# A change to a kernel

A Trainium2 kernel in raw Bass. Each change is traced through the code before it is run; then its result is given, and at the end why.

## The inputs

From the reference program:

~~~python
D_MODEL = 1024
BATCH = 1
SEQ = 1024
DEPTH = 1
MLA_HEADS = 8
MLA_NOPE = 64
MLA_ROPE = 32
MLA_V = 64
MLA_QK = MLA_NOPE + MLA_ROPE
MLA_Q_RANK = 256
MLA_KV_RANK = 128
RET_HEADS = 4
RET_DK = 64
RET_DV = 128
CHUNK = 128
Q_BLOCK = 128
D_FF = 4 * D_MODEL
ROPE_BASE = 10000.0
EPS = 1e-5
MLA_WIDTH = MLA_HEADS * MLA_V
RET_WIDTH = RET_HEADS * RET_DV
MIX_WIDTH = MLA_WIDTH + RET_WIDTH
ALPHA = (2.0 * DEPTH) ** 0.25
BETA = (8.0 * DEPTH) ** -0.25
IN_SPLITS = (MLA_Q_RANK, MLA_KV_RANK, MLA_ROPE,
             RET_HEADS * RET_DK, RET_HEADS * RET_DK, RET_WIDTH, RET_WIDTH)
IN_WIDTH = sum(IN_SPLITS)
IN_OFFSETS = tuple(int(v) for v in np.cumsum(IN_SPLITS)[:-1])
DEPTH_2 = 2
GRID_W = 64
CTX_LEN = 256
EPS_2 = 1e-6
A_WIDTH = D_MODEL // 2
A_CONV_W = 31
B_GROUPS = 4
B_WIDTH = D_MODEL // 2
B_GROUP_DIM = B_WIDTH // B_GROUPS
C_WIDTH = D_MODEL // 2
C_CONV_W = 3
HEAD_DIM = 64
N_Q_HEADS = (D_MODEL // 2) // HEAD_DIM
N_KV_HEADS = max(N_Q_HEADS // 4, 1)
WINDOW = 128
def setup_inputs(seed=0):
    out = dict(first_inputs(seed))
    for name, value in second_inputs(seed + 1).items():
        if name != "x":
            out[name + "_2"] = value
    return out
def setup_inputs(seed=0):
    import zlib
    import numpy as np
    out = dict(_drawn_inputs(seed))
    spreads = {}
    factors = {'ln_in_b': 2.671,
     'b_ada': 5.873,
     'mla_q_norm': 8.0,
     'w_uq': 7.744,
     'mla_kv_norm': 8.0,
     'ret_gn_g': 8.0,
     'ret_gn_b': 8.0,
     'ln1_b': 2.723,
     'ln2_b': 2.805,
     'ctx_2': 44.679,
     'c_ctx_2': 3.06,
     'e_norm_2': 8.0,
     'e_b_mod_2': 5.225,
     'e_a_conv_b_2': 8.0,
     'e_a_ln_g_2': 8.0,
     'e_a_ln_b_2': 8.0,
     'e_a_pw_b_2': 8.0,
     'o_norm_2': 7.707,
     'o_b_mod_2': 3.638,
     'o_sink_2': 8.0,
     'final_norm_2': 24.638}
    for name, (base, spread) in spreads.items():
        noise = np.random.default_rng([zlib.crc32(name.encode()), seed]).standard_normal(out[name].shape)
        drawn = base * np.exp(spread * noise) if base else spread * noise
        out[name] = __import__('jax').numpy.asarray(drawn.astype(out[name].dtype))
    for name, factor in factors.items():
        out[name] = (out[name] * factor).astype(out[name].dtype)
    return out
~~~

## The kernel

This version passes the check below. Parts that the changes do not touch are left out, as marked.

~~~python
from contextlib import ExitStack
import concourse.bass as bass
import numpy as np
from concourse import mybir
F32 = mybir.dt.float32
F32R = mybir.dt.float32r
BF16 = mybir.dt.bfloat16
I32 = mybir.dt.int32
ALU = mybir.AluOpType
ACT = mybir.ActivationFunctionType
AX = mybir.AxisListType
P = 128
D = 1024
KT = D // P
# ... lines 15 to 21 stand in the diff
N_Q, HEAD = 8, 64
GRID_W = 64
CONV_W = 31
PAD = CONV_W // 2
EPS_1, EPS_2 = 1e-5, 1e-6
ALPHA = 2.0 ** 0.25
IN_KR = 320
# ... lines 29 to 39 left out
VEC, _at = {}, 0
for _name, _n in VEC_PARTS:
    VEC[_name] = _at
    _at += _n
N_VEC = _at
def shape_constants():
# ... lines 46 to 93 left out
    for length in (SEQ, CTX):
        tiles = []
        for parity in range(2):
            for m in range(length // 2 // P):
                l = 2 * (m * P + np.arange(P)) + parity
                a = 2 * np.pi * (np.outer(l, np.arange(length // 2)) % length) / length
                tiles.append(np.concatenate([np.cos(a), np.sin(a)], 1))
        out[f"dft_{length}"] = np.concatenate(tiles).astype(np.float32)
    return out
def mask_constants():
    q, k = np.arange(P)[:, None], np.arange(P)[None, :]
    return np.concatenate([np.eye(P), np.where(k > q, NEG, 0.0), np.where(k < q, NEG, 0.0)], 1).astype(np.float32)
# ... lines 106 to 112 stand in the diff
        current = [0]
        def S(name):
            mine = named.setdefault(current[0], {})
            if name not in mine:
                mine[name] = banks_of_signals[current[0] % 2][len(mine)]
            return mine[name]
        def whole(name):
            return ctx.enter_context(nc.semaphore(name))
# ... lines 121 to 124 left out
        X = at("X", [P, KT, SEQ], F32, 0)
        RAW = [at(f"RAW{s}", [P, KT, P], F32, 32 * kb + 4 * kb * s) for s in range(2)]
        WH = [at(f"WH{s}", [P, KT, P], F32R, 40 * kb + 4 * kb * s) for s in range(2)]
        WL = [at(f"WL{s}", [P, KT, P], F32R, 48 * kb + 4 * kb * s) for s in range(2)]
        small = [56 * kb]
        def keep(name, shape, dt):
            n = int(np.prod(shape[1:])) * (2 if dt == BF16 else 4)
            t = at(name, shape, dt, small[0])
            small[0] += (n + 31) // 32 * 32
            return t
        IDENT = keep("IDENT", [P, P], F32)
        ONES = keep("ONES", [P, P], F32)
        MASKS = keep("MASKS", [P, 3 * P], BF16)
        V = keep("V", [P, N_VEC], F32)
        MODA = keep("MODA", [P, 48], F32)
        MODE = keep("MODE", [P, 24, 2], F32)
        MODO = keep("MODO", [P, 24, 2], F32)
        CACT = keep("CACT", [P, 8], F32)
        C2ACT = keep("C2ACT", [P, 8, 2], F32)
        GS = keep("GS", [P, 2, 8, 2], F32)
        KC = keep("KC", [P, CTX], F32)
        VC = keep("VC", [P, 2, P], F32)
        BNS = keep("BNS", [P, 8, 4, 6], F32)
# ... lines 148 to 153 stand in the diff
        def Z(name, shape, dt, offset_kb):
            return at(name, shape, dt, z0 + int(offset_kb * kb))
        HH = Z("HH", [P, KT, SEQ], F32R, 80)
        HL = Z("HL", [P, KT, SEQ], F32R, 112)
        T32 = [Z(f"T32_{s}", [P, SEQ], F32, 72 + 4 * s) for s in range(2)]
        G = [ctx.enter_context(nc.psum_tensor(f"G{s}", [P, 1024], F32)) for s in range(2)]
        M = [ctx.enter_context(nc.psum_tensor(f"M{s}", [P, 1024], F32)) for s in range(2)]
        raw_loaded = [whole(f"raw_loaded{s}") for s in range(2)]
        raw_used = [whole(f"raw_used{s}") for s in range(2)]
        w_split = [whole(f"w_split{s}") for s in range(2)]
        unit_done = [whole(f"unit_done{s}") for s in range(2)]
        unit_freed = [whole(f"unit_freed{s}") for s in range(2)]
        left = {k: whole(f"stages_left_by_{k}") for k in ("act", "pe", "dve")}
        w_high = whole("w_high")
        split_begun = whole("split_begun")
        q_half = whole("q_half")
        moved = whole("moved")
        def vec(name, i=0, n=1):
            return V[:, VEC[name] + i:VEC[name] + i + n]
        stages = []
        count = {"raw": 0, "unit": 0, "dma": 0}
        def stage(name, progs, raw=None, units=0, dmas=(), per_unit=1):
            n_raw = sum(2 * n for n, _ in raw or [])
            stages.append(dict(name=name, progs=progs, raw=raw or [], r0=count["raw"], u0=count["unit"],
                               units=units, per_unit=per_unit, dmas=list(dmas), dma_end=count["dma"] + 16 * len(dmas)))
            count["raw"] += n_raw
            count["unit"] += units
            count["dma"] += 16 * len(dmas)
        def info(name):
            return next(s for s in stages if s["name"] == name)
        def cols(w, c0):
            return lambda s, i: w[:, bass.ds(c0 + i * 256 + s * P, P)].rearrange("(k p) n -> p k n", p=P)
        def load_unit(sp, r2, s, src, view):
            need(sp, raw_used[s], r2)
            sp.dma_start(view, src).then_inc(raw_loaded[s], 16)
        def split_unit(pool, s, r2, u2):
            pool.wait_ge(raw_loaded[s], r2 * 16 + 16)
            need(pool, unit_done[s], u2)
            pool.sem_inc(split_begun, 1)
            pool.tensor_scalar(WH[s][:], RAW[s][:], 1.0, 0.0, ALU.mult, ALU.add).then_inc(w_high, 1)
            pool.wait_ge(w_high, u2 * 2 + s + 1)
            need(pool, w_split[s], u2)
            pool.tensor_tensor(WL[s][:], RAW[s][:], WH[s][:].bitcast(F32), ALU.subtract).then_inc(w_split[s], 1)
            pool.wait_ge(w_split[s], u2 + 1)
            pool.sem_inc(raw_used[s], 1)
# ... lines 199 to 201 left out
        def gemm_unit(pe, s, u2, T, acts, order=range(KT), ready=None):
            hi, lo = acts
# ... lines 204 to 216 left out
        def lead_in(name, T, signal, tiles=range(KT), freed=None):
            def first_unit(pe):
                ready = {k: (S(signal), i + 1) for i, k in enumerate(tiles)}
                if freed:
                    pe.wait_ge(S(freed[0]), freed[1])
                gemm_unit(pe, 0, info(name)["u0"] // 2, T, (HH, HL),
                          [k for k in range(KT) if k not in ready] + list(tiles), ready)
            return first_unit
        def gemm_pairs(pe, u0, n_pairs, T, acts, after=None, led=False):
# ... lines 226 to 232 left out
        def turns(eng, n, body):
            body(0)
            if n > 1:
                with eng.Fori(1, n) as i:
                    body(i)
        def need(eng, signal, value):
            if not isinstance(value, int) or value > 0:
                eng.wait_ge(signal, value)
        def unit_ready(eng, U):
            eng.wait_ge(unit_done[U % 2], U // 2 + 1)
        MP = Z("MP", [P, KT, P], F32, 72)
        MS = [Z(f"MS{s}", [P, 2, P], F32, 76 + s) for s in range(2)]
        def mod_begin(dve):
            dve.sem_inc(S("mod_rows"), 1)
            for s in range(2):
                dve.sem_inc(S(f"mod_read{s}"), 1)
# ... lines 249 to 260 left out
        def mod_sum(pe, s, n, width):
            pe.wait_ge(S(f"mod_part{s}"), n + 1)
            pe.wait_ge(S(f"mod_read{s}"), n + 1)
            for c in range(width):
                m = pe.matmul(M[s][:, c:c + 1], MS[s][:, c, :], ONES[:, 0:1], start=True, stop=True)
            m.then_inc(S(f"mod_sum{s}"), 1)
        def mod_add(dve, s, n, dst, bias):
            dve.wait_ge(S(f"mod_sum{s}"), n + 1)
            dve.tensor_scalar(dst, M[s][:, 0:dst.shape[-1]], bias, None, ALU.add).then_inc(S(f"mod_read{s}"), 1)
# ... lines 270 to 285 left out
        def h_act(act, tag, ready, T, src, scale, shift, hh=None):
            for f in range(KT):
                act.wait_ge(ready, f + 1)
                if f >= 2:
                    act.wait_ge(S(tag + "_lo"), f - 1)
                act.activation(T32[f % 2][:, :T], src(f), ACT.Identity, bias=shift(f),
                               scale=scale(f)).then_inc(S(tag + "_t32"), 1)
                act.wait_ge(S(tag + "_t32"), f + 1)
                act.activation(HH[:, f, :T], T32[f % 2][:, :T], ACT.Copy).then_inc(S(tag + "_hi"), 1)
        def h_low(dve, tag, f, T):
            dve.wait_ge(S(tag + "_hi"), f + 1)
            dve.tensor_tensor(HL[:, f, :T], T32[f % 2][:, :T], HH[:, f, :T].bitcast(F32),
                              ALU.subtract).then_inc(S(tag + "_lo"), 1)
# ... lines 299 to 338 left out
            dve.tensor_tensor(MODA[:, 0:16], G[0][:, 0:16], vec("b_ada", 0, 16), ALU.add).then_inc(S("mod_in"), 1)
# ... lines 340 to 349 left out
            dve.tensor_tensor(MODA[:, 16:24], G[1][:, 0:8], vec("b_ada", 16, 8), ALU.add).then_inc(S("mod_in"), 1)
# ... lines 351 to 661 left out
        VH = [Z(f"VH{s}", [P, NT, MLA_V], F32, 48 + 2 * s) for s in range(2)]
# ... lines 663 to 667 left out
        SCALE_M = MLA_QK ** -0.5
        causal, before = MASKS[:, P:2 * P], MASKS[:, 2 * P:3 * P]
        identb = MASKS[:, 0:P]
        PARTS = [("q", 0), ("q", 1), ("swap", 0), ("k", 0), ("swap", 1), ("k", 1), ("v", 0)]
        N_PARTS = len(PARTS)
        PART = M[1][:, 512:1024]
        MNEG, MSUM, MRDEN, MMAX = [Z(n, [P, 2, NT], F32, 95.5 + 0.0625 * j)
# ... lines 675 to 836 left out
        def turn_stage(tag, att, tile0, gate=None, tmp=None):
# ... lines 838 to 859 left out
            def act_(act):
                for j in range(4):
                    act.wait_ge(S(tag + "_out"), j + 1)
                    act.activation(HH[:, tile0 + j, :], tmp[j % 2][:], ACT.Copy).then_inc(S(tag + "_hi"), 1)
# ... lines 864 to 869 left out
        NSQ = [Z(f"NSQ{s}", [P, SEQ], F32, 4 * s) for s in range(2)]
        NR = Z("NR", [P, SEQ], F32, 8)
        def out_stage(name, w, T, X_, gate, led, squares, first_ada=None):
            along = first_ada is not None
            def gather(dve, f):
                src = [NSQ[i % 2][:, :T] if squares else X_[:, i, :T] for i in range(KT)]
                if squares:
                    dve.wait_ge(S(name + "_sq"), f + 1)
                else:
                    U = info(name)["u0"] + f
# ... lines 880 to 886 left out
            def dve_(dve):
# ... lines 888 to 901 left out
            def act_(act):
                u0 = info(name)["u0"]
                for f in range(KT if squares else 0):
                    act.wait_ge(unit_freed[(u0 + f) % 2], (u0 + f) // 2 + 1)
                    if f >= 2:
                        act.wait_ge(S(name + "_acc"), max(f - 2, 1))
                    act.activation(NSQ[f % 2][:, :T], X_[:, f, :T], ACT.Square).then_inc(S(name + "_sq"), 1)
            def pe_(pe):
                gemm_pairs(pe, info(name)["u0"], 4, T, (HH, HL), led=True,
                           after=late_sum if along else None)
                if along:
                    mod_sum(pe, 1, 3, 1)
            def sp_(sp, r0):
                with_ada(sp, r0, KT, lambda j: w[:, j * P:(j + 1) * P].rearrange("(k p) n -> p k n", p=P), first_ada)
            progs = dict(lead=lead_in(name, T, *led), pe=pe_, dve=dve_, act=act_)
            if along:
# ... lines 918 to 925 stand in the diff
            for k in range(len(tiles)):
                if ready:
                    pe.wait_ge(ready, k + 1)
                for n in range(nt):
                    m = pe.matmul(dst[:, n * w:(n + 1) * w], ONES[:], tiles[k][:, n * w:(n + 1) * w],
                                  start=(k == 0), stop=(k == len(tiles) - 1))
# ... lines 932 to 934 left out
        def norm_stage(tag, X_, T, mean, eps, finish_dve, finish_act, n_tiles=KT, sq=NSQ, r=NR, gathered=False,
                       dmas=()):
            tiles = [X_[:, f, :T] for f in range(n_tiles)]
            width = n_tiles * P
            squares = mean or not gathered
            def pe_(pe):
                if mean:
                    ones_sum(pe, M[0], T, [r] if gathered else tiles).then_inc(S(tag + "_mean"), 1)
                if squares:
                    ones_sum(pe, M[1], T, [sq[k % 2] for k in range(n_tiles)], ready=S(tag + "_sq"),
                             used=S(tag + "_squ")).then_inc(S(tag + "_var"), 1)
                else:
                    ones_sum(pe, M[1], T, [r]).then_inc(S(tag + "_var"), 1)
            def dve_(dve):
                if mean:
                    dve.wait_ge(S(tag + "_mean"), 1)
                    for f in range(n_tiles):
                        dve.scalar_tensor_tensor(out=tiles[f], in0=M[0][:, :T], scalar=-1.0 / width, in1=tiles[f],
                                                 op0=ALU.mult, op1=ALU.add).then_inc(S(tag + "_c"), 1)
                dve.wait_ge(S(tag + "_sd"), 1)
                dve.reciprocal(r[:, :T], r[:, :T]).then_inc(S(tag + "_r"), 1)
                dve.wait_ge(S(tag + "_r"), 1)
                finish_dve(dve, tag, r)
            def act_(act):
                for f in range(n_tiles if squares else 0):
                    if mean:
                        act.wait_ge(S(tag + "_c"), f + 1)
                    if f >= 2:
                        act.wait_ge(S(tag + "_squ"), f - 1)
                    act.activation(sq[f % 2][:, :T], tiles[f], ACT.Square).then_inc(S(tag + "_sq"), 1)
                act.wait_ge(S(tag + "_var"), 1)
                act.activation(r[:, :T], M[1][:, :T], ACT.Sqrt, bias=vec(eps), scale=1.0 / width)\
# ... lines 967 to 1099 stand in the diff
            def dve_(dve, tag, r):
                for f in range(KT + 1):
                    if f < KT:
                        if f >= 2:
                            dve.wait_ge(S(tag + "_t32"), f - 1)
                        dve.tensor_tensor(XN[f % 2][:], X_[:, f, :T], r[:, :T], ALU.mult).then_inc(S(tag + "_xn"), 1)
                    if f:
                        h_low(dve, tag, f - 1, T)
            def act_(act, tag):
                h_act(act, tag, S(tag + "_xn"), T, lambda f: XN[f % 2][:], lambda f: GS[:, layer, f, c:c + 1],
                      lambda f: mod[:, f, c:c + 1])
# ... lines 1111 to 1114 left out
        def even_layer(tag, X_, T, c, r_known=None):
            rms_h(tag + "n", X_, T, 0, c, gathered=False, r_known=r_known)
            w = T + 2 * PAD
            U = Z(tag + "U", [P, 4, w], F32, 0)
            GA = Z(tag + "GA", [P, 4, T], F32, 17)
            VB = Z(tag + "VB", [P, 4, T], F32, 33)
            GB = Z(tag + "GB", [P, 4, T], F32, 49)
# ... lines 1122 to 1126 left out
            def conv(dve, a, b):
                for q in range(a, b):
                    j, k = divmod(q, CONV_W)
                    src, wk = U[:, j, k:k + T], V[:, VEC["conv_w"] + j * CONV_W + k:VEC["conv_w"] + j * CONV_W + k + 1]
# ... lines 1131 to 1182 left out
            FW = Z(tag + "FW", [P, 4, P], F32, 96)
            DFTD = Z(tag + "DFTD", [P, 256], F32, 98)
# ... lines 1185 to 1288 left out
            stage(fn, dict(act=fo_act, pe=fo_pe, dve=fo_dve, sp_free=fo_sp), raw=[(n_tok // 2, None)],
                  dmas=[(FW[:], A["e_b_fw"].rearrange("g d e -> d g e")), (DFTD[:], A["dft_d"])])
            def ln_dve(dve, t_, r):
                for j in range(4):
                    dve.tensor_tensor(U[:, j, 0:T], U[:, j, 0:T], r[:, :T], ALU.mult).then_inc(S(t_ + "_xn"), 1)
            def ln_act(act, t_):
                for j in range(4):
                    act.wait_ge(S(t_ + "_xn"), j + 1)
                    act.activation(U[:, j, 0:T], U[:, j, 0:T], ACT.Silu, bias=vec("a_ln_b", j),
                                   scale=vec("a_ln_g", j)).then_inc(S(t_ + "_s"), 1)
# ... lines 1299 to 1302 left out
            def pw_pe(pe):
                r0 = info(pn)["r0"]
                for j in range(4):
# ... lines 1306 to 1312 left out
                    m.then_inc(raw_used[j % 2], 1)
            def pw_dve(dve):
                r0 = info(pn)["r0"]
                for j in range(4):
                    dve.wait_ge(raw_used[j % 2], (r0 + j) // 2 + 1)
                    dve.scalar_tensor_tensor(out=GA[:, j, :], in0=G[j % 2][:, :T], scalar=vec("pw_b", j),
                                             in1=GA[:, j, :], op0=ALU.add, op1=ALU.mult).then_inc(S(pn + "_g"), 1)
                    dve.wait_ge(S(pn + "_hi"), j + 1)
                    dve.tensor_tensor(HL[:, j, :T], GA[:, j, :], HH[:, j, :T].bitcast(F32),
                                      ALU.subtract).then_inc(S(pn + "_lo"), 1)
            def pw_act(act):
                for j in range(4):
                    act.wait_ge(S(pn + "_g"), j + 1)
                    act.activation(HH[:, j, :T], GA[:, j, :], ACT.Copy).then_inc(S(pn + "_hi"), 1)
            def pw_sp(sp, r0):
                for j in range(4):
                    load_unit(sp, (r0 + j) // 2, j % 2,
                              A["e_a_pw_w"][:, j * P:(j + 1) * P].rearrange("(k p) n -> p k n", p=P),
                              RAW[j % 2][:, 0:4, :])
            stage(pn, dict(act=pw_act, pe=pw_pe, dve=pw_dve, sp_free=pw_sp), raw=[(2, None)])
            out_stage(tag + "out", A["e_w_out"], T, X_, lambda f: MODE[:, 16 + f, c:c + 1],
                      (pn + "_lo", range(4), (pn + "_g", 3)), squares=True)
# ... lines 1335 to 1341 stand in the diff
                for f in range(2 * q, 2 * q + 2):
                    for t in range(2):
                        m = pe.transpose(M[q % 2][:, 256 * (f % 2) + t * P:256 * (f % 2) + (t + 1) * P],
                                         CT[:, t, f * P:(f + 1) * P], IDENT[:])
                m.then_inc(S("cin_tr"), 1)
        def cin_dve(dve):
            for q in range(4):
# ... lines 1349 to 1351 left out
        def cin_act(act):
            act.wait_ge(S("er_sum"), 1)
            act.activation(ER[:], G[0][:], ACT.Sqrt, bias=vec("eps2"), scale=1.0 / D).then_inc(S("er_sd"), 1)
# ... lines 1355 to 1378 left out
        SX = Z("SX", [P, 4, SEQ + 2], F32, 0)
        CB = Z("CB", [P, 4, SEQ], F32, 16.25)
        OQ = Z("OQ", [P, 4, SEQ], F32, 32.25)
        OK = Z("OK", [P, SEQ], F32, 48.25)
        OV = Z("OV", [P, SEQ], F32, 52.25)
# ... lines 1384 to 1389 left out
        def odd_act(act):
            u0 = info("odd")["u0"]
            for j in range(26):
                kind = odd_units[j][0]
# ... lines 1394 to 1451 left out
        WC, WS = Z("WC", [P, SEQ], F32, 96), Z("WS", [P, SEQ], F32, 100)
        OTMP = Z("OTMP", [P, SEQ], F32, 104)
        SWAPW = Z("SWAPW", [P, P], F32, 108)
# ... lines 1455 to 1484 left out
            def low(j):
                src, hi, lo = split_parts(j)
                dve.wait_ge(S("oj_hi"), j + 1)
                dve.tensor_tensor(lo, src, hi[:].bitcast(F32), ALU.subtract).then_inc(S("oj_lo"), 1)
# ... lines 1489 to 1536 left out
        WNEG, WSUM, WSINK, WRDEN = [Z(n, [P, 2, N_Q], F32, 106 + 0.0625 * i)
# ... lines 1538 to 1540 left out
        SCALE_W = HEAD ** -0.5
# ... lines 1542 to 1762 left out
        "ln1_g": tiles(g["ln1_g"]), "ln1_b": tiles(g["ln1_b"]), "ln2_g": tiles(g["ln2_g"]),
        "ln2_b": tiles(g["ln2_b"]), "e_norm": tiles(g["e_norm_2"]), "o_norm": tiles(g["o_norm_2"]),
        "b_ada": tiles(g["b_ada"]), "e_b": tiles(g["e_b_mod_2"]),
        "o_b": tiles(g["o_b_mod_2"]), "q_norm": tiles(g["mla_q_norm"]), "kv_norm": tiles(g["mla_kv_norm"]),
# ... lines 1767 to 1795 left out
~~~

## The check

Each version is built for the chip and then run in the instruction-level simulator with its race detector on. The run must end, and the outputs must be finite and agree with the reference within bounds. A version can fail by a data race, a semaphore race, a deadlock, NaN or inf, wrong values, a read of memory that it has not written, or a refusal by the build. The simulator fills memory that was never written with NaN and refuses most reads of bytes that still belong to an earlier tile.

## Change 1, to the kernel above

~~~diff
--- before.py
+++ after.py
@@ -15,7 +15,6 @@
 SEQ = 1024
 CTX = 256
 D_FF = 4096
-N_CHUNK = D_FF // D
 MLA_HEADS, NOPE, ROPE, MLA_V = 8, 64, 32, 64
 MLA_QK = NOPE + ROPE
 RET_HEADS, RET_DK = 4, 64
@@ -106,7 +105,7 @@
 def build_program(nc, A, out):
     ctx = ExitStack()
     with ctx:
-        BANK = 40
+        BANK = 56
         banks_of_signals = [[ctx.enter_context(nc.semaphore(f"stage_signal_{b}_{i}")) for i in range(BANK)]
                             for b in range(2)]
         named = {}
@@ -148,6 +147,7 @@
         MV = keep("MV", [P, 32, 2], F32)
         SD = keep("SD", [P, 32], F32)
         RS = keep("RS", [P, 32], F32)
+        GSL, BSL = keep("GSL", [P, 8], F32), keep("BSL", [P, 8], F32)
         assert small[0] <= 64 * kb, small[0]
         z0 = small[0]
         assert base + z0 + 144 * kb <= 229368, base + z0 + 144 * kb
@@ -918,8 +918,6 @@
                 stage(name, dict(sp_free=sp_, **progs), raw=[(8, None)], units=8, per_unit=2)
             else:
                 stage(name, progs, raw=[(4, cols(w, 0))], units=8)
-        out_stage("wout", A["w_out"], SEQ, X, lambda f: MODA[:, 16 + f:17 + f],
-                  ("mturn_lo", range(4)), squares=False, first_ada=40)
         def ones_sum(pe, dst, T, tiles, ready=None, used=None):
             nt = max(1, T // 512)
             w = T // nt
@@ -967,133 +965,392 @@
                    .then_inc(S(tag + "_sd"), 1)
                 finish_act(act, tag)
             stage(tag, dict(act=act_, pe=pe_, dve=dve_), dmas=dmas)
+        def half(h):
+            return slice(512 * h, 512 * h + 512)
+        N_F = 5
+        FHT = [Z(f"FHT{i}", [P, SEQ], F32R, 4 * i) for i in range(N_F)]
+        FLT = [Z(f"FLT{i}", [P, SEQ], F32R, 20 + 4 * i) for i in range(N_F)]
+        T2 = [Z(f"T2_{s}", [P, SEQ], F32, 40 + 4 * s) for s in range(2)]
+        HSQ = [Z(f"HSQ{s}", [P, 512], F32, 48 + 2 * s) for s in range(2)]
+        HNR = [Z(f"HNR{s}", [P, 512], F32, 52 + 2 * s) for s in range(2)]
         ER = Z("ER", [P, SEQ], F32, 56)
-        def ln_finish(g, b, scale=None, shift=None):
-            def dve_(dve, tag, r):
-                for f in range(KT + 1):
-                    if f < KT:
-                        dve.scalar_tensor_tensor(out=X[:, f, :], in0=X[:, f, :], scalar=vec(g, f), in1=r[:],
-                                                 op0=ALU.mult, op1=ALU.mult).then_inc(S(tag + "_g"), 1)
-                    if f < KT and scale is not None:
-                        dve.wait_ge(S(tag + "_g"), f + 1)
-                        dve.tensor_scalar(X[:, f, :], X[:, f, :], vec(b, f), None, ALU.add).then_inc(S(tag + "_x"), 1)
-                    if f and scale is not None:
-                        h_low(dve, tag, f - 1, SEQ)
-                    if f and scale is None:
-                        dve.wait_ge(S(tag + "_xsq"), f)
-                        if f > 1:
-                            if f > 2:
-                                dve.wait_ge(S(tag + "_acc"), f - 2)
-                            dve.tensor_tensor(ER[:], NSQ[0][:] if f == 2 else ER[:], NSQ[(f - 1) % 2][:], ALU.add)\
-                               .then_inc(S(tag + "_acc"), 1)
-            def act_(act, tag):
-                if scale is not None:
-                    h_act(act, tag, S(tag + "_x"), SEQ, lambda f: X[:, f, :], scale, shift)
+        TN = [Z(f"TN{s}", [P, 512], F32, 60 + 2 * s) for s in range(2)]
+        HT = [Z(f"HT{s}", [P, 512], F32, 64 + 2 * s) for s in range(2)]
+        WMS = [Z(f"WMS{s}", [P, 2, P], F32, 68 + s) for s in range(2)]
+        RH = Z("RH", [P, 512], F32, 70)
+        CT = Z("CT", [P, 2, D], F32, 72)
+        ct_in = whole("ct_in")
+        N_C = D_FF // 512
+        LAST = N_C - 1
+        def ff_half(c):
+            return [x for n in range(2) for x in [("a", c, j, n) for j in range(4)] + [("b", c, f, n) for f in range(KT)]]
+        WF = [("o", 0, f, n) for n in range(2) for f in range(KT)] + ff_half(0)
+        for c in range(1, LAST):
+            WF += [("a", c, j, 2) for j in range(0 if c == 1 else 1, 4)]
+            if c + 1 < LAST:
+                WF.append(("a", c + 1, 0, 2))
+            WF += [("b", c, f, 2) for f in range(KT)]
+        WF += ff_half(LAST)
+        WF_AT = {u: i for i, u in enumerate(WF)}
+        A_AT = {u: i for i, u in enumerate([u for u in WF if u[0] == "a"])}
+        wf_mods = [("w_ada", "b_ada", MODA, 40 + j) for j in range(8)] + \
+            [("e_w_mod", "e_b", MODE, j) for j in range(24)] + [("o_w_mod", "o_b", MODO, j) for j in range(24)]
+        mod_behind, wf_loads, unit_load, mod_load = {}, [], {}, {}
+        for i, (kind, c, f, n) in enumerate(WF):
+            unit_load[i] = len(wf_loads)
+            wf_loads.append(("w", i))
+            if (kind == "o" and n == 0) or (n == 2 and (kind == "a" or f % 2)):
+                q = len(mod_load)
+                mod_behind[i], mod_load[q] = q, len(wf_loads)
+                wf_loads.append(("m", q))
+        assert len(mod_load) == len(wf_mods) and len(wf_loads) % 2 == 0 and len(WF) % 2 == 0
+        def wf_cols(n):
+            return slice(0, SEQ) if n == 2 else half(n)
+        def wf_U(i):
+            return info("wf")["u0"] + i
+        def wf_sp(sp, r0):
+            for what, i in wf_loads:
+                r = r0 + (unit_load if what == "w" else mod_load)[i]
+                if what == "m":
+                    w, _, _, j = wf_mods[i]
+                    src = A[w][:, j * P:(j + 1) * P]
+                    dst = RAW[r % 2][:]
+                else:
+                    kind, c, f, n = WF[i]
+                    src = {"o": lambda: A["w_out"][:, f * P:(f + 1) * P],
+                           "a": lambda: A["w_ff1"][:, c * 512 + f * P:c * 512 + (f + 1) * P],
+                           "b": lambda: A["w_ff2"][c * 512:(c + 1) * 512, f * P:(f + 1) * P]}[kind]()
+                    dst = RAW[r % 2][:, 0:4 if kind == "b" else 8, :]
+                load_unit(sp, r // 2, r % 2, src.rearrange("(k p) n -> p k n", p=P), dst)
+        def wf_pool(pool):
+            r0 = info("wf")["r0"]
+            for i, (kind, c, f, n) in enumerate(WF):
+                r, U = r0 + unit_load[i], wf_U(i)
+                k = 4 if kind == "b" else 8
+                raw, hi, lo = RAW[r % 2][:, 0:k, :], WH[U % 2][:, 0:k, :], WL[U % 2][:, 0:k, :]
+                pool.wait_ge(raw_loaded[r % 2], (r // 2) * 16 + 16)
+                need(pool, unit_done[U % 2], U // 2)
+                pool.tensor_scalar(hi, raw, 1.0, 0.0, ALU.mult, ALU.add).then_inc(w_high, 1)
+                pool.wait_ge(w_high, U + 1)
+                need(pool, w_split[U % 2], U // 2)
+                pool.tensor_tensor(lo, raw, hi.bitcast(F32), ALU.subtract).then_inc(w_split[U % 2], 1)
+                pool.wait_ge(w_split[U % 2], U // 2 + 1)
+                pool.sem_inc(raw_used[r % 2], 1)
+        def wf_unit(pe, i):
+            kind, c, f, n = WF[i]
+            U, s = wf_U(i), wf_U(i) % 2
+            pe.wait_ge(w_split[s], U // 2 + 1)
+            need(pe, unit_freed[s], U // 2)
+            order = list(range(4 if kind == "b" else KT))
+            if i == 0:
+                order = order[4:] + order[:4]
+            if kind == "a" and c == 0 and f == 0:
+                pe.wait_ge(S("l1_lo"), KT * (n + 1))
+            for j, k in enumerate(order):
+                if i == 0 and k < 4:
+                    pe.wait_ge(S("mturn_lo"), k + 1)
+                if kind == "b":
+                    pe.wait_ge(S("ff_lo"), A_AT["a", c, k, n] + 1)
+                    hi, lo = FHT[(4 * c + k) % N_F], FLT[(4 * c + k) % N_F]
+                else:
+                    hi, lo = HH[:, k, :], HL[:, k, :]
+                for part, moving in ((WH, hi), (WH, lo), (WL, hi)):
+                    for h in ((0, 1) if n == 2 else (n,)):
+                        m = pe.matmul(G[s][:, half(h)], part[s][:, k, :], moving[:, half(h)],
+                                      start=(j == 0 and part is WH and moving is hi),
+                                      stop=(j == len(order) - 1 and part is WL))
+            m.then_inc(unit_done[s], 1)
+        def wf_lead(pe):
+            wf_unit(pe, 0)
+        def norm_mean_pe(pe, tag, h):
+            pe.wait_ge(S(tag + "_acc"), 7 * h + 7)
+            pe.matmul(M[0][:, half(h)], ONES[:], HNR[h][:], start=True, stop=True).then_inc(S(tag + "_mean"), 1)
+        def norm_var_pe(pe, tag, h):
+            for f in range(KT):
+                pe.wait_ge(S(tag + "_sq"), KT * h + f + 1)
+                pe.matmul(M[1][:, half(h)], ONES[:], HSQ[f % 2][:], start=(f == 0), stop=(f == KT - 1))\
+                  .then_inc(S(tag + "_squ"), 1)
+        MOD_COL = 1020
+        def wf_mod_sum(pe, q):
+            width = 1 if q < 8 else 2
+            pe.wait_ge(S("mod_part"), q + 1)
+            if q >= 2:
+                pe.wait_ge(S("mod_read"), q - 1)
+            for x in range(width):
+                m = pe.matmul(M[q % 2][:, MOD_COL + x:MOD_COL + x + 1], WMS[q % 2][:, x, :], ONES[:, 0:1],
+                              start=True, stop=True)
+            m.then_inc(S("mod_sum"), 1)
+        def wf_pe(pe):
+            after = {("o", 0, 0, 1): lambda: norm_mean_pe(pe, "l1", 0), ("o", 0, 2, 1): lambda: norm_var_pe(pe, "l1", 0),
+                     ("a", 0, 0, 0): lambda: norm_mean_pe(pe, "l1", 1), ("a", 0, 2, 0): lambda: norm_var_pe(pe, "l1", 1),
+                     ("a", LAST, 0, 1): lambda: norm_mean_pe(pe, "l2", 0),
+                     ("a", LAST, 3, 1): lambda: norm_var_pe(pe, "l2", 0)}
+            for i, u in enumerate(WF):
+                if i:
+                    wf_unit(pe, i)
+                if i in mod_behind:
+                    wf_mod_sum(pe, mod_behind[i])
+                if u in after:
+                    after[u]()
+            norm_mean_pe(pe, "l2", 1)
+            norm_var_pe(pe, "l2", 1)
+        def wf_act(act):
+            for t in range(2):
+                act.dma_start(CT[:, t, :], A["ctx"][t * P:(t + 1) * P, :]).then_inc(ct_in, 16)
+            def squares(tag, h):
+                for f in range(KT):
+                    g = KT * h + f
+                    act.wait_ge(S(tag + "_c"), g + 1)
+                    if g >= 2:
+                        act.wait_ge(S(tag + "_squ"), g - 1)
+                    act.activation(HSQ[f % 2][:], X[:, f, half(h)], ACT.Square).then_inc(S(tag + "_sq"), 1)
+            def root(tag, h):
+                act.wait_ge(S(tag + "_squ"), KT * h + KT)
+                if h:
+                    act.wait_ge(S(tag + "_xn"), KT)
+                act.activation(RH[:], M[1][:, half(h)], ACT.Sqrt, bias=vec("eps1"), scale=1.0 / D)\
+                   .then_inc(S(tag + "_sd"), 1)
+            def first_finish(h):
+                act.wait_ge(S("l1_gs"), 3)
+                for f in range(KT):
+                    g = KT * h + f
+                    act.wait_ge(S("l1_xn"), g + 1)
+                    if g >= 2:
+                        act.wait_ge(S("l1_lo"), g - 1)
+                    act.activation(HT[f % 2][:], TN[f % 2][:], ACT.Identity, bias=BSL[:, f:f + 1], scale=GSL[:, f:f + 1])\
+                       .then_inc(S("l1_t32"), 1)
+                    act.wait_ge(S("l1_t32"), g + 1)
+                    act.activation(HH[:, f, half(h)], HT[f % 2][:], ACT.Copy).then_inc(S("l1_hi"), 1)
+                    act.activation(X[:, f, half(h)], TN[f % 2][:], ACT.Identity, bias=vec("ln1_b", f),
+                                   scale=vec("ln1_g", f)).then_inc(S("l1_x"), 1)
+            def second_finish(h):
+                for f in range(KT):
+                    g = KT * h + f
+                    act.wait_ge(S("l2_xn"), g + 1)
+                    act.activation(X[:, f, half(h)], TN[f % 2][:], ACT.Identity, bias=vec("ln2_b", f),
+                                   scale=vec("ln2_g", f)).then_inc(S("l2_x"), 1)
+                    act.wait_ge(S("l2_x"), g + 1)
+                    if f >= 2:
+                        act.wait_ge(S("l2_er"), 7 * h + max(f - 2, 1))
+                    elif h:
+                        act.wait_ge(S("l2_er"), 6 + f)
+                    act.activation(HT[f % 2][:], X[:, f, half(h)], ACT.Square).then_inc(S("l2_xsq"), 1)
+            def feed(u):
+                i, a = WF_AT[u], A_AT[u]
+                _, c, j, n = u
+                U, s, t, cc = wf_U(i), wf_U(i) % 2, T2[a % 2], wf_cols(n)
+                unit_ready(act, U)
+                if a >= 2:
+                    act.wait_ge(S("ff_lo"), a - 1)
+                act.activation(t[:, cc], G[s][:, cc], ACT.Relu).then_inc(unit_freed[s], 1)
+                act.wait_ge(unit_freed[s], U // 2 + 1)
+                act.activation(t[:, cc], t[:, cc], ACT.Square).then_inc(S("ff_sq"), 1)
+                act.wait_ge(S("ff_sq"), a + 1)
+                act.activation(FHT[(4 * c + j) % N_F][:, cc], t[:, cc], ACT.Copy).then_inc(S("ff_hi"), 1)
+            squares("l1", 0)
+            root("l1", 0)
+            first_finish(0)
+            feed(("a", 0, 0, 0))
+            squares("l1", 1)
+            feed(("a", 0, 1, 0))
+            feed(("a", 0, 2, 0))
+            root("l1", 1)
+            feed(("a", 0, 3, 0))
+            first_finish(1)
+            for u in A_AT:
+                if u[1] in range(1, LAST) or u[1] == 0 and u[3] == 1 or u[1] == LAST and u[3] == 0:
+                    feed(u)
+            feed(("a", LAST, 0, 1))
+            squares("l2", 0)
+            for j in range(1, 4):
+                feed(("a", LAST, j, 1))
+            root("l2", 0)
+            second_finish(0)
+            squares("l2", 1)
+            root("l2", 1)
+            second_finish(1)
+        def wf_dve(dve):
+            rows_done = [0]
+            def mod_rows_of(q):
+                r = info("wf")["r0"] + mod_load[q]
+                xs = [CACT[:]] if q < 8 else [C2ACT[:, :, 0], C2ACT[:, :, 1]]
+                dve.wait_ge(raw_loaded[r % 2], (r // 2) * 16 + 16)
+                if q >= 2:
+                    dve.wait_ge(S("mod_sum"), q - 1)
+                for k in range(KT):
+                    for x, v in enumerate(xs):
+                        acc = WMS[q % 2][:, x, :]
+                        if k == 0:
+                            dve.tensor_scalar(acc, RAW[r % 2][:, 0, :], v[:, 0:1], None, ALU.mult)\
+                               .then_inc(S("mod_row"), 1)
+                        else:
+                            dve.wait_ge(S("mod_row"), rows_done[0] + 1 - len(xs))
+                            dve.scalar_tensor_tensor(out=acc, in0=RAW[r % 2][:, k, :], scalar=v[:, k:k + 1], in1=acc,
+                                                     op0=ALU.mult, op1=ALU.add).then_inc(S("mod_row"), 1)
+                        rows_done[0] += 1
+                dve.wait_ge(S("mod_row"), rows_done[0])
+                dve.sem_inc(raw_used[r % 2], 1)
+                dve.sem_inc(S("mod_part"), 1)
+            def mod_add_of(q):
+                _, bias, dst, j = wf_mods[q]
+                dve.wait_ge(S("mod_sum"), q + 1)
+                if q < 8:
+                    dve.tensor_scalar(dst[:, j:j + 1], M[q % 2][:, MOD_COL:MOD_COL + 1], vec(bias, j), None, ALU.add)\
+                       .then_inc(S("mod_read"), 1)
+                else:
+                    dve.tensor_scalar(dst[:, j, :], M[q % 2][:, MOD_COL:MOD_COL + 2], vec(bias, j), None, ALU.add)\
+                       .then_inc(S("mod_read"), 1)
+            def freed(u):
+                U = wf_U(WF_AT[u])
+                dve.wait_ge(unit_freed[U % 2], U // 2 + 1)
+            def evict(u, gate, behind=None):
+                _, c, f, n = u
+                U, cc = wf_U(WF_AT[u]), wf_cols(n)
+                unit_ready(dve, U)
+                if behind:
+                    freed(behind)
+                if u[0] == "b" and c == 0:
+                    dve.wait_ge(S("l1_x"), KT * n + f + 1)
+                if u[0] == "b":
+                    dve.wait_ge(S("mod_read"), 8)
+                dve.scalar_tensor_tensor(out=X[:, f, cc], in0=G[U % 2][:, cc], scalar=gate, in1=X[:, f, cc],
+                                         op0=ALU.mult, op1=ALU.add).then_inc(unit_freed[U % 2], 1)
+            def evict_out(f, n):
+                evict(("o", 0, f, n), MODA[:, 16 + f:17 + f])
+            b_units = [u for u in WF if u[0] == "b"]
+            def evict_ff(u):
+                k = b_units.index(u)
+                evict(u, MODA[:, 40 + u[2]:41 + u[2]], b_units[k - 1] if k else None)
+            def feed_low(u):
+                _, c, j, n = u
+                a, cc, k = A_AT[u], wf_cols(n), (4 * c + j) % N_F
+                dve.wait_ge(S("ff_hi"), a + 1)
+                dve.tensor_tensor(FLT[k][:, cc], T2[a % 2][:, cc], FHT[k][:, cc].bitcast(F32), ALU.subtract)\
+                   .then_inc(S("ff_lo"), 1)
+            def gather(tag, last, f, h):
+                if f == 0:
                     return
+                freed(last(f, h))
+                if f > 1:
+                    dve.wait_ge(S(tag + "_acc"), 7 * h + f - 1)
+                dve.tensor_tensor(HNR[h][:], X[:, 0, half(h)] if f == 1 else HNR[h][:], X[:, f, half(h)], ALU.add)\
+                   .then_inc(S(tag + "_acc"), 1)
+            def gather_out(f, h):
+                gather("l1", lambda f, h: ("o", 0, f, h), f, h)
+            def gather_ff(f, h):
+                gather("l2", lambda f, h: ("b", LAST, f, h), f, h)
+            def center(tag, h):
+                dve.wait_ge(S(tag + "_mean"), h + 1)
                 for f in range(KT):
-                    act.wait_ge(S(tag + "_g"), f + 1)
-                    act.activation(X[:, f, :], X[:, f, :], ACT.Identity, bias=vec(b, f), scale=1.0)\
-                       .then_inc(S(tag + "_x"), 1)
-                    act.wait_ge(S(tag + "_x"), f + 1)
-                    if f >= 2:
-                        act.wait_ge(S(tag + "_acc"), max(f - 2, 1))
-                    act.activation(NSQ[f % 2][:], X[:, f, :], ACT.Square).then_inc(S(tag + "_xsq"), 1)
-            return dve_, act_
-        norm_stage("ln1", X, SEQ, True, "eps1", *ln_finish("ln1_g", "ln1_b", lambda f: MODA[:, 32 + f:33 + f],
-                                                           lambda f: MODA[:, 24 + f:25 + f]), gathered=True)
-        FH = Z("FH", [P, KT, SEQ], F32R, 0)
-        FL = Z("FL", [P, KT, SEQ], F32R, 32)
-        T2 = [Z(f"T2_{s}", [P, SEQ], F32, 64 + 4 * s) for s in range(2)]
-        PER_CHUNK = 3 * KT // N_CHUNK
-        def ff_mod(q):
-            if q >= 2 * PER_CHUNK:
-                return None
-            return (("e_w_mod", "e_b", MODE) if q < PER_CHUNK else ("o_w_mod", "o_b", MODO)) + (q % PER_CHUNK,)
-        def ff_r2(c, q):
-            return c * (8 + PER_CHUNK) + (info("ff")["r0"] // 2 + min(q // 2, PER_CHUNK) + q // 2)
-        def ff_mod_rows(dve, c, q):
-            if ff_mod(q):
-                mod_rows(dve, q % 2, ff_r2(c, q) + 1, c * (4 * PER_CHUNK) + 2 * q, [C2ACT[:, :, 0], C2ACT[:, :, 1]])
-        def ff_mod_sum(pe, c, q):
-            if ff_mod(q):
-                mod_sum(pe, q % 2, c * PER_CHUNK + q // 2, 2)
-        def ff_mod_add(dve, c, q):
-            if ff_mod(q):
-                _, bias, dst, j = ff_mod(q)
-                mod_add(dve, q % 2, c * PER_CHUNK + q // 2,
-                        dst[:, bass.ds(c * PER_CHUNK + j, 1), :].rearrange("p a b -> p (a b)"),
-                        V[:, bass.ds(c * PER_CHUNK + (VEC[bias] + j), 1)])
-        def ff_pool(pool):
-            u0 = info("ff")["u0"]
-            def chunk(c):
-                for q in range(2 * KT):
-                    split_unit(pool, q % 2, ff_r2(c, q), c * 8 + (u0 // 2 + q // 2))
-            turns(pool, N_CHUNK, chunk)
-        def ff_pe(pe):
-            u0 = info("ff")["u0"]
-            def chunk(c):
-                for q in range(2 * KT):
-                    ready = {k: (S("ff_lo"), c * 8 + (k + 2)) for k in range(KT)} if q == KT else None
-                    if q or not isinstance(c, int):
-                        gemm_unit(pe, q % 2, c * 8 + (u0 // 2 + q // 2), SEQ, (FH, FL) if q >= KT else (HH, HL),
-                                  ready=ready)
-                    if q:
-                        ff_mod_sum(pe, c, q - 1)
-            turns(pe, N_CHUNK, chunk)
-        def ff_act(act):
-            u0 = info("ff")["u0"]
-            with act.Fori(0, N_CHUNK) as c:
-                for j in range(KT):
-                    s = j % 2
-                    act.wait_ge(unit_done[s], c * 8 + (u0 // 2 + j // 2 + 1))
-                    act.wait_ge(S("ff_lo"), c * 8 + (max(j - 1, 0) + 1))
-                    act.activation(T2[s][:], G[s][:], ACT.Relu).then_inc(unit_freed[s], 1)
-                    act.wait_ge(unit_freed[s], c * 8 + (u0 // 2 + j // 2 + 1))
-                    act.activation(T2[s][:], T2[s][:], ACT.Square).then_inc(S("ff_sq"), 1)
-                    act.wait_ge(S("ff_sq"), c * 8 + (j + 1))
-                    act.activation(FH[:, j, :], T2[s][:], ACT.Copy).then_inc(S("ff_hi"), 1)
-        def ff_dve(dve):
-            u0 = info("ff")["u0"]
-            dve.sem_inc(S("ff_lo"), 1)
-            mod_begin(dve)
-            with dve.Fori(0, N_CHUNK) as c:
-                for j in range(KT):
-                    ff_mod_rows(dve, c, j)
-                    dve.wait_ge(S("ff_hi"), c * 8 + (j + 1))
-                    dve.tensor_tensor(FL[:, j, :], T2[j % 2][:], FH[:, j, :].bitcast(F32),
-                                      ALU.subtract).then_inc(S("ff_lo"), 1)
-                    if j:
-                        ff_mod_add(dve, c, j - 1)
-                for f in range(KT):
-                    s = f % 2
-                    ff_mod_rows(dve, c, KT + f)
-                    dve.wait_ge(unit_done[s], c * 8 + (u0 // 2 + 4 + f // 2 + 1))
-                    dve.wait_ge(unit_freed[s], c * 8 + (u0 // 2 + 4 + f // 2))
-                    dve.scalar_tensor_tensor(out=X[:, f, :], in0=G[s][:], scalar=MODA[:, 40 + f:41 + f],
-                                             in1=X[:, f, :], op0=ALU.mult, op1=ALU.add).then_inc(unit_freed[s], 1)
-                    ff_mod_add(dve, c, KT + f - 1)
-            for s in range(2):
-                dve.wait_ge(S(f"mod_read{s}"), N_CHUNK * PER_CHUNK + 1)
+                    dve.scalar_tensor_tensor(out=X[:, f, half(h)], in0=M[0][:, half(h)], scalar=-1.0 / D,
+                                             in1=X[:, f, half(h)], op0=ALU.mult, op1=ALU.add).then_inc(S(tag + "_c"), 1)
+            def inverse(tag, h):
+                dve.wait_ge(S(tag + "_sd"), h + 1)
+                dve.reciprocal(RH[:], RH[:]).then_inc(S(tag + "_r"), 1)
+                dve.wait_ge(S(tag + "_r"), h + 1)
+            def scaled(tag, f, h):
+                g = KT * h + f
+                if g >= 2:
+                    dve.wait_ge(S(tag + "_x"), g - 1)
+                dve.wait_ge(S(tag + "_c"), g + 1)
+                dve.tensor_tensor(TN[f % 2][:], X[:, f, half(h)], RH[:], ALU.mult).then_inc(S(tag + "_xn"), 1)
+            def low(f, h):
+                dve.wait_ge(S("l1_hi"), KT * h + f + 1)
+                dve.tensor_tensor(HL[:, f, half(h)], HT[f % 2][:], HH[:, f, half(h)].bitcast(F32), ALU.subtract)\
+                   .then_inc(S("l1_lo"), 1)
+            def rms_add(f, h):
+                if f == 0:
+                    return
+                dve.wait_ge(S("l2_xsq"), KT * h + f + 1)
+                if f > 1:
+                    dve.wait_ge(S("l2_er"), 7 * h + f - 1)
+                dve.tensor_tensor(ER[:, half(h)], HT[0][:] if f == 1 else ER[:, half(h)], HT[f % 2][:], ALU.add)\
+                   .then_inc(S("l2_er"), 1)
+            dve.tensor_tensor(GSL[:], vec("ln1_g", 0, 8), MODA[:, 32:40], ALU.mult).then_inc(S("l1_gs"), 1)
+            dve.tensor_tensor(BSL[:], vec("ln1_b", 0, 8), MODA[:, 32:40], ALU.mult).then_inc(S("l1_gs"), 1)
+            dve.wait_ge(S("l1_gs"), 2)
+            dve.tensor_tensor(BSL[:], BSL[:], MODA[:, 24:32], ALU.add).then_inc(S("l1_gs"), 1)
+            for f in range(KT):
+                mod_rows_of(f)
+                evict_out(f, 0)
+                if f:
+                    mod_add_of(f - 1)
+                    gather_out(f - 1, 0)
+            gather_out(KT - 1, 0)
+            mod_add_of(7)
+            evict_out(0, 1)
+            center("l1", 0)
+            for f in (1, 2):
+                evict_out(f, 1)
+                gather_out(f, 1)
+            inverse("l1", 0)
+            scaled("l1", 0, 0)
+            for f in range(1, KT):
+                scaled("l1", f, 0)
+                low(f - 1, 0)
+                if f in (1, 3, 5, 7):
+                    evict_out(3 + f // 2, 1)
+                    gather_out(3 + f // 2, 1)
+            low(KT - 1, 0)
+            evict_out(7, 1)
+            gather_out(7, 1)
+            feed_low(("a", 0, 0, 0))
+            center("l1", 1)
+            for j in (1, 2):
+                feed_low(("a", 0, j, 0))
+            inverse("l1", 1)
+            feed_low(("a", 0, 3, 0))
+            scaled("l1", 0, 1)
+            for f in range(1, KT):
+                scaled("l1", f, 1)
+                low(f - 1, 1)
+                evict_ff(("b", 0, f - 1, 0))
+            low(KT - 1, 1)
+            evict_ff(("b", 0, KT - 1, 0))
+            next_q = [8]
+            for i in range(WF_AT["a", 0, 0, 1], len(WF)):
+                u = WF[i]
+                if u == ("a", LAST, 0, 1):
+                    break
+                if next_q[0] in mod_load and i + 1 in mod_behind and mod_behind[i + 1] == next_q[0]:
+                    if next_q[0] > 8:
+                        mod_add_of(next_q[0] - 1)
+                    mod_rows_of(next_q[0])
+                    next_q[0] += 1
+                feed_low(u) if u[0] == "a" else evict_ff(u)
+                if u == ("b", LAST - 1, KT - 1, 2):
+                    mod_add_of(next_q[0] - 1)
+                if u[0] == "b" and u[1] == LAST and u[2] >= 1:
+                    gather_ff(u[2] - 1, 0)
+            gather_ff(KT - 1, 0)
+            feed_low(("a", LAST, 0, 1))
+            center("l2", 0)
+            for j in range(1, 4):
+                feed_low(("a", LAST, j, 1))
+            inverse("l2", 0)
+            scaled("l2", 0, 0)
+            for f in range(1, KT):
+                scaled("l2", f, 0)
+                rms_add(f - 1, 0)
+                evict_ff(("b", LAST, f - 1, 1))
+                gather_ff(f - 1, 1)
+            rms_add(KT - 1, 0)
+            evict_ff(("b", LAST, KT - 1, 1))
+            gather_ff(KT - 1, 1)
+            center("l2", 1)
+            dve.wait_ge(S("mod_read"), len(wf_mods))
             for l, (mod, gain) in enumerate(((MODE, "e_norm"), (MODO, "o_norm"))):
                 for c in range(2):
                     dve.scalar_tensor_tensor(out=GS[:, l, :, c], in0=mod[:, 8:16, c], scalar=1.0,
                                              in1=vec(gain, 0, 8), op0=ALU.add, op1=ALU.mult).then_inc(S("gs"), 1)
-        def ff_sp(sp, r0):
-            with sp.Fori(0, N_CHUNK) as c:
-                for q in range(2 * KT):
-                    s, f = q % 2, q % KT
-                    src = A["w_ff1"][:, bass.ds(c * D + f * P, P)] if q < KT else \
-                        A["w_ff2"][bass.ds(c * D, D), f * P:(f + 1) * P]
-                    load_unit(sp, ff_r2(c, q), s, src.rearrange("(k p) n -> p k n", p=P), RAW[s][:])
-                    if ff_mod(q):
-                        w, _, _, j = ff_mod(q)
-                        load_unit(sp, ff_r2(c, q) + 1, s, A[w][:, bass.ds(c * (PER_CHUNK * P) + j * P, P)]
-                                  .rearrange("(k p) n -> p k n", p=P), RAW[s][:])
-        stage("ff", dict(lead=lead_in("ff", SEQ, "ln1_lo"), act=ff_act, pe=ff_pe, dve=ff_dve, sp_free=ff_sp, pool=ff_pool),
-              raw=[((8 + PER_CHUNK) * N_CHUNK, None)], units=16 * N_CHUNK)
-        CT = Z("CT", [P, 2, D], F32, 44)
-        norm_stage("ln2", X, SEQ, True, "eps1", *ln_finish("ln2_g", "ln2_b"),
-                   dmas=[(CT[:, t, :], A["ctx"][t * P:(t + 1) * P, :]) for t in range(2)])
+            inverse("l2", 1)
+            scaled("l2", 0, 1)
+            for f in range(1, KT):
+                scaled("l2", f, 1)
+                rms_add(f - 1, 1)
+            rms_add(KT - 1, 1)
+        stage("wf", dict(lead=wf_lead, act=wf_act, pe=wf_pe, dve=wf_dve, sp_free=wf_sp, pool=wf_pool),
+              raw=[(len(wf_loads) // 2, None)], units=len(WF))
         def rms_h(tag, X_, T, layer, c, gathered=True, r_known=None):
             mod = (MODE, MODO)[layer]
             XN = [Z(f"XN{tag}{s}", [P, T], F32, 12 + 4 * s) for s in range(2)]
@@ -1335,7 +1592,7 @@
         XC = Z("XC", [P, KT, CTX], F32, 22)
         def cin_pe(pe):
             ones_sum(pe, G[0], SEQ, [ER]).then_inc(S("er_sum"), 1)
-            pe.wait_ge(moved, info("ln2")["dma_end"])
+            pe.wait_ge(ct_in, 32)
             for q in range(4):
                 if q >= 2:
                     pe.wait_ge(S("cin_x"), q - 1)
~~~

### Trace

1. The diff in order:
 - `N_CHUNK` is removed.
 - `BANK` goes from 40 to 56 signals per bank, two banks.
 - `GSL`, `BSL` are added, 32 bytes each per partition.
 - The `wout` call of `out_stage` is removed.
 - Stages `wout`, `ln1`, `ff`, `ln2` become one stage `wf`. It has new buffers at Z 0 to 80 KiB, new semaphore `ct_in`, the unit list `WF`, load list `wf_loads`, and new programs for SP, Pool, PE, ACT and DVE. PSUM use: G[0..1], M[0..1], and columns 1020 and 1021 of M.
 - `cin_pe` waits on `ct_in` at 32.

2. Unit counts. N_C = 8, LAST = 7. The "o" units are 16 and `ff_half(0)` gives 24. c=1 gives 4+1+8 = 13, c=2..5 give 12 each, c=6 gives 3+8 = 11, and `ff_half(7)` gives 24. The sum is 136, even. Mod loads: 8 behind "o", 24 behind full-width "a", 24 behind odd "b", 56 in all, equal to `wf_mods`. Loads are 192, even. The assert holds.

3. Buffers. FHT fills 0-20, FLT 20-40, T2 40-48, HSQ 48-52, HNR 52-56, ER 56-60, TN 60-64, HT 64-68, WMS 68-70, RH 70-72, CT 72-80; HH starts at 80. Nothing overlaps among them. The kept area grows by 64 bytes; its total cannot be formed from the printed lines. CT shares bytes with T32; stage-entry waits are left out.

4. FHT ring: can `a(c+1,0)` overwrite a slot that `b(c)` reads? For c=2, b reads slots 8..11 mod 5 = 3,4,0,1, and `a(3,0)` writes 12 mod 5 = 2. The next, `a(3,1)`, writes slot 3, and its `feed` waits on `unit_done` of a unit that PE runs after `b(2,7)`. The Trainium skill says matmuls complete in program order, which closes this.

5. RAW slots are shared by Pool and DVE. `load_unit` waits `raw_used[s] >= r2`, and each load gets exactly one increment, from Pool after `w_split` or from DVE after `mod_row`. The next load of a slot cannot start earlier, so no increment can stand in for another. `wf_pool` omits `split_begun`; any waiters would be in lines left out.

6. PSUM mod columns. Columns 1020 and 1021 lie in the second bank of M. Mods q=0..7 run during "o" n=0, before the h=1 mean, which waits `l1_acc` 14. Mods from q=8 need DVE rows issued after the l1 work. The h=0 sums use the first bank. No overlap of use appears.

7. Halves of HH. ACT writes `HH[:, f, half(0)]` while PE still runs "o" n=1, which reads only `half(1)`. The h=0 write follows `l1_acc` 7, hence all eight evictions of n=0. Closed.

8. `gather_out(1,1)` reads `X[:,0]` but waits only on the other parity's `unit_freed`. The write, `evict_out(0,1)`, was issued ahead of eight `center` operations and `evict_out(1,1)`, and `freed` waits for that last one. VectorE is a strict FIFO, so the earlier write lies behind that increment.

9. First norm: does ACT block PE? ACT does `feed(("a",0,0,0))`, then `squares("l1",1)`. At g=10 it waits `l1_squ >= 9`, which comes from `norm_var_pe(pe, "l1", 1)` placed after `("a",0,2,0)`. That PE unit waits for the unit two earlier on its G slot, `a(0,0,0)`, whose Relu has already incremented `unit_freed`. `a(0,1,0)` needs `o(0,7,1)`, evicted by DVE. The wait is met.

10. Second norm, same question. ACT does `feed(("a", LAST, 0, 1))`, then `squares("l2", 0)`, and only afterwards `for j in range(1, 4): feed(("a", LAST, j, 1))`. In `squares`, f=0 and f=1 go through once `l2_c` rises: DVE runs `gather_ff(7,0)`, `feed_low(a(7,0,1))`, `center("l2",0)`, with the mean coming from PE after `a(7,0,1)`. At f=2, g=2, and ACT waits `l2_squ >= 1`.

11. Who raises `l2_squ`? Only `norm_var_pe(pe, "l2", ...)`. Its first call is `("a", LAST, 3, 1): lambda: norm_var_pe(pe, "l2", 0)`, run after `wf_unit` of that unit. The four units a(7,0..3,1) are consecutive in WF: positions 124..127 (112 + 12 units of half 0). Taking u0 as even, a(7,1,1) and a(7,3,1) both use G[1]; with an odd u0 both use G[0].

12. `wf_unit` for `a(7,3,1)` does `need(pe, unit_freed[s], U // 2)`, which counts every earlier unit of that parity, `a(7,1,1)` included. The only increment for `a(7,1,1)` is the Relu in `feed(("a", LAST, 1, 1))` on ACT, which stands after `squares("l2",0)` in ACT's queue. So ACT at g=2 waits for PE's variance matmul, PE waits at `a(7,3,1)` for G to be freed, and the freeing instruction is behind ACT's wait.

13. Can another engine break it? DVE never frees an "a" unit: `feed_low` increments `ff_lo` only. It will itself stop at `feed_low(a(7,1,1))`, waiting on `ff_hi`. Pool and SP raise neither `l2_squ` nor `unit_freed`. The difference from step 9 is the index: variance after j=2 needs only j=0 freed, while variance after j=3 needs j=1 freed. The cycle stands on every schedule.

14. Remaining places. `second_finish` with `l2_er`: f=4 waits for 2, the add that read HT[0]; f=5 waits for 3; h=1 starts at 6 and 7. These match `rms_add`. Mod adds end at q=55 after `b(6,7,2)`, giving `mod_read` 56. No second fault is seen there.

15. Weighing: the cycle of steps 10 to 13 is certain and depends only on program order and printed waits. Nothing printed before it shows a race or a bad value. The forecast is that the run stops in the last feed-forward chunk, with ACT waiting on `l2_squ`, PE on `unit_freed`, and DVE on `ff_hi`.

Verdict before the run: it deadlocks (chance of passing: 3 in 100).

### Result

The version deadlocked.

~~~text
DeadlockException: Deadlock detected!
simulate(): machine quiescent with 46 timeline(s) still parked — deadlock:
  core 0 I-16058: parked on SemWait { wait: SyncWait { sync_type: semaphore, id: 221, ant_name: Some("unit_freed1"), wait_mode: sem_ge_imm, wait_value: Some(71), wait_reg: None }, receive_overhead_ns: 29 }
  core 0 I-1
~~~

## Trying a fix

Steps 10 to 13 found this fault. The message's `unit_freed1` at 71 fits PE's wait before `a(LAST,3,1)`: WF position 127 with `u0` 16 gives U = 143, whose 71st release must come from `a(LAST,1,1)`. The other parked lines are cut off.

~~~diff
--- before.py
+++ after.py
@@ -1085,5 +1085,5 @@
                      ("a", 0, 0, 0): lambda: norm_mean_pe(pe, "l1", 1), ("a", 0, 2, 0): lambda: norm_var_pe(pe, "l1", 1),
                      ("a", LAST, 0, 1): lambda: norm_mean_pe(pe, "l2", 0),
-                     ("a", LAST, 3, 1): lambda: norm_var_pe(pe, "l2", 0)}
+                     ("a", LAST, 2, 1): lambda: norm_var_pe(pe, "l2", 0)}
             for i, u in enumerate(WF):
                 if i:
~~~

The variance now follows `a(LAST,2,1)`, which needs only `a(LAST,0,1)` released, and ACT does that before `squares("l2", 0)`. The squares finish, ACT feeds j = 1, and PE can enter j = 3. Counts, buffers and bank halves stay unchanged. The second norm's tail and the following stages have not been reached; the omitted `split_begun` increment, whose waiters, if any, are in lines left out, is the chief remaining risk. Chance of passing: 80 in 100.

The patched version passed the check.

The run confirms that calling the variance one unit earlier cures the deadlock; the patched version was not run on a chip. No count, wait or buffer changed. By the printed waits, feeding j = 1 ahead of `squares("l2", 0)` on ACT would be another place to mend; that was not run. The risk named for `split_begun` did not show.

## Why change 1 failed

The rule comes from the code: a wait cannot be met when its only increment stands, in program order, behind a wait that needs this one met first. Before the change `ln2` was a stage of its own, and ACT's `ff_act` released the "a" units with none of the norm's squares among them. A chip would hang too (not run), since the Trainium skill's page on debugging hangs lists unsatisfiable waits as a cause.

The trace in hindsight. The forecast was right. Steps 10 to 12 decided it. Recounted: 16 + 24 + 13 + 48 + 11 = 112, so half 1 of the last chunk starts at 124, and 56 mod loads plus 136 units make 192. The message settles the parity left open in step 11: G[1]. The `u0` of 16 is read back from the count of 71, since the stages that set it are in lines left out. ACT's wait on `l2_squ` and step 13's stop of DVE on `ff_hi` follow from the code, but the printed part of the message does not show them. Steps 3 and 5 left the kept-area total, stage entry and any waiters of `split_begun` to unprinted lines; the patched version passes with those untouched.

To carry over. When one engine's queue interleaves freeing accumulator slots with work that needs another engine's later step, check that the other engine can reach that step without a slot that this queue frees only behind the wait; here the first norm's call after j = 2 was safe and the second's after j = 3 was not.
